# Filler matmuls on TensorE across the outputs, reload, finish and peer stages to hold its clock up

A Trainium2 kernel in raw Bass, reviewed for correctness before it was run.

## The reference

~~~python
import math
import jax, jax.numpy as jnp
from jax import lax
import numpy as np
D_MODEL = 1024
BATCH = 1
SEQ = 512
DEPTH = 2
CTX_LEN = 256
GRID_W = 64
DEEPNORM_ALPHA = (2.0 * DEPTH) ** 0.25
DEEPNORM_BETA = (8.0 * DEPTH) ** -0.25
LN_EPS = 1e-6
SSD_HEAD_DIM = 64
D_SSD = D_MODEL
SSD_HEADS = D_SSD // SSD_HEAD_DIM
SSD_GROUPS = 4
SSD_HPG = SSD_HEADS // SSD_GROUPS
SSD_STATE = 128
SSD_CHUNK = 128
CONV_W = 5
CONV_CH = D_SSD + 2 * SSD_GROUPS * SSD_STATE
POOL_GROUPS = 4
POOL_CH = D_MODEL // 8
POOL_WINDOWS = (2, 4, 8, 16)
POOL_OUT = D_MODEL // POOL_GROUPS
PEER_HEADS = 8
N_KEYS = 128
N_EXPERTS = N_KEYS * N_KEYS
PEER_TOPK = 16
PEER_QDIM = 256
D_HALF = PEER_QDIM // 2
PEER_BLOCK = 128
COL_B = D_SSD
COL_C = COL_B + SSD_GROUPS * SSD_STATE
COL_DTF = COL_C + SSD_GROUPS * SSD_STATE
COL_DTB = COL_DTF + SSD_HEADS
SCAN_COLS = COL_DTB + SSD_HEADS
COL_Z = SCAN_COLS
COL_POOL = COL_Z + D_SSD
COL_GP = COL_POOL + POOL_GROUPS * POOL_CH
COL_GS = COL_GP + D_MODEL
W_IN_COLS = COL_GS + D_MODEL
kernel_name = "hybrid_pool_ssd_peer_diffusion_block"
def layer_norm(x, g, b):
    xf = x.astype(jnp.float32)
    mu = jnp.mean(xf, axis=-1, keepdims=True)
    var = jnp.mean(jnp.square(xf - mu), axis=-1, keepdims=True)
    return ((xf - mu) * lax.rsqrt(var + LN_EPS) * g + b).astype(x.dtype)
def depthwise_conv(u, w, b):
    out = lax.conv_general_dilated(
        u, w[:, None, :], window_strides=(1,),
        padding=[(CONV_W // 2, CONV_W // 2)],
        dimension_numbers=("NWC", "WIO", "NWC"),
        feature_group_count=u.shape[-1])
    return out + b
def box_mean(u, w):
    L = u.shape[1]
    lo_off = w // 2
    hi_off = w - 1 - lo_off
    uf = u.astype(jnp.float32)
    cs = jnp.concatenate([jnp.zeros_like(uf[:, :1]), jnp.cumsum(uf, axis=1)], axis=1)
    t = jnp.arange(L)
    lo = jnp.maximum(t - lo_off, 0)
    hi = jnp.minimum(t + hi_off, L - 1)
    cnt = (hi - lo + 1).astype(jnp.float32).reshape((1, L) + (1,) * (u.ndim - 2))
    return ((cs[:, hi + 1] - cs[:, lo]) / cnt).astype(u.dtype)
def pool_branch(u, pool_w, pool_scale, on_grid):
    b, L, _ = u.shape
    ug = u.reshape(b, L, POOL_GROUPS, POOL_CH)
    outs = []
    for gi, w in enumerate(POOL_WINDOWS):
        ui = ug[:, :, gi]
        if on_grid:
            rows = L // GRID_W
            grid = box_mean(ui.reshape(b, rows, GRID_W, POOL_CH), w)
            grid = jnp.swapaxes(box_mean(jnp.swapaxes(grid, 1, 2), w), 1, 2)
            pooled = grid.reshape(b, L, POOL_CH)
        else:
            pooled = box_mean(ui, w)
        outs.append(pooled - ui)
    mixed = jnp.stack(outs, axis=2)
    y = jnp.einsum("blgc,gco->blgo", mixed, pool_w).reshape(b, L, D_MODEL)
    return y * pool_scale
def ssd_prepare(proj_scan, conv_w, conv_b):
    b, L, _ = proj_scan.shape
    xbc = jax.nn.silu(depthwise_conv(proj_scan[..., :COL_DTF], conv_w, conv_b))
    xh = xbc[..., :D_SSD].reshape(b, L, SSD_GROUPS, SSD_HPG, SSD_HEAD_DIM)
    bm = xbc[..., COL_B:COL_C].reshape(b, L, SSD_GROUPS, SSD_STATE)
    cm = xbc[..., COL_C:COL_DTF].reshape(b, L, SSD_GROUPS, SSD_STATE)
    dt_f = proj_scan[..., COL_DTF:COL_DTB].reshape(b, L, SSD_GROUPS, SSD_HPG)
    dt_b = proj_scan[..., COL_DTB:SCAN_COLS].reshape(b, L, SSD_GROUPS, SSD_HPG)
    return xh, bm, cm, dt_f, dt_b
def ssd_scan(xh, bm, cm, dt_raw, a_log, dt_bias, h0, reverse, with_output):
    if reverse:
        xh, bm, cm, dt_raw = [jnp.flip(t, 1) for t in (xh, bm, cm, dt_raw)]
    b, L = xh.shape[:2]
    nc = L // SSD_CHUNK
    dt = jax.nn.softplus(dt_raw + dt_bias.reshape(SSD_GROUPS, SSD_HPG))
    a = -jnp.exp(a_log.reshape(SSD_GROUPS, SSD_HPG))
    chunk = lambda t: t.reshape((b, nc, SSD_CHUNK) + t.shape[2:])
    xc, bc, cc, dtc = chunk(xh), chunk(bm), chunk(cm), chunk(dt)
    a_cum = jnp.cumsum(dtc * a, axis=2)
    decay_to_end = jnp.exp(a_cum[:, :, -1:] - a_cum)
    states = jnp.einsum("bcsgn,bcsgrp->bcgrpn", bc, (decay_to_end * dtc)[..., None] * xc)
    chunk_decay = jnp.exp(a_cum[:, :, -1])
    def step(h, inp):
        s, d = inp
        return d[..., None, None] * h + s, h
    h_last, h_in = lax.scan(step, h0, (jnp.moveaxis(states, 1, 0), jnp.moveaxis(chunk_decay, 1, 0)))
    if not with_output:
        return None, h_last
    h_in = jnp.moveaxis(h_in, 0, 1)
    seg = a_cum[:, :, :, None] - a_cum[:, :, None, :]
    lower = (jnp.arange(SSD_CHUNK)[:, None] >= jnp.arange(SSD_CHUNK)[None, :])[None, None, :, :, None, None]
    decay = jnp.exp(jnp.where(lower, seg, -jnp.inf))
    cb = jnp.einsum("bclgn,bcsgn->bclsg", cc, bc)
    wgt = cb[..., None] * decay * dtc[:, :, None]
    y = jnp.einsum("bclsgr,bcsgrp->bclgrp", wgt, xc)
    y = y + jnp.einsum("bclgn,bcgrpn->bclgrp", cc, h_in) * jnp.exp(a_cum)[..., None]
    y = y.reshape(b, L, SSD_GROUPS, SSD_HPG, SSD_HEAD_DIM)
    if reverse:
        y = jnp.flip(y, 1)
    return y, h_last
def bidir_ssd(xh, bm, cm, dt_f, dt_b, a_log, dt_bias, h0_f, h0_b, with_output):
    y_f, h_f = ssd_scan(xh, bm, cm, dt_f, a_log[0], dt_bias[0], h0_f, False, with_output)
    y_b, h_b = ssd_scan(xh, bm, cm, dt_b, a_log[1], dt_bias[1], h0_b, True, with_output)
    y = y_f + y_b if with_output else None
    return y, h_f, h_b
def ssd_finish(y, xh, z, d_skip, norm_g, w_ssd_out):
    b, L = y.shape[:2]
    y = y + d_skip.reshape(SSD_GROUPS, SSD_HPG)[..., None] * xh
    yg = (y.reshape(b, L, D_SSD) * jax.nn.silu(z)).astype(jnp.float32)
    yg = yg.reshape(b, L, SSD_GROUPS, D_SSD // SSD_GROUPS)
    yg = yg * lax.rsqrt(jnp.mean(yg * yg, axis=-1, keepdims=True) + LN_EPS)
    y = (yg.reshape(b, L, D_SSD) * norm_g).astype(z.dtype)
    return y @ w_ssd_out
def mixer_out(proj, y_ssd, xh, d_skip, norm_g, w_ssd_out, pool_w, pool_scale, w_o, on_grid):
    y_pool = pool_branch(proj[..., COL_POOL:COL_GP], pool_w, pool_scale, on_grid)
    y_s = ssd_finish(y_ssd, xh, proj[..., COL_Z:COL_POOL], d_skip, norm_g, w_ssd_out)
    merged = (jax.nn.sigmoid(proj[..., COL_GP:COL_GS]) * y_pool
              + jax.nn.sigmoid(proj[..., COL_GS:W_IN_COLS]) * y_s)
    return merged @ w_o
def peer(h, w_q, sub_keys, u_tab, v_tab):
    b, L, _ = h.shape
    q = (h @ w_q).reshape(b, L, PEER_HEADS, 2, D_HALF)
    scores = jnp.einsum("blhtd,htkd->blhtk", q, sub_keys)
    sv, si = lax.top_k(scores, PEER_TOPK)
    n_cand = PEER_TOPK * PEER_TOPK
    cand_s = (sv[..., 0, :, None] + sv[..., 1, None, :]).reshape(b, L, PEER_HEADS, n_cand)
    cand_i = (si[..., 0, :, None] * N_KEYS + si[..., 1, None, :]).reshape(b, L, PEER_HEADS, n_cand)
    top_s, pos = lax.top_k(cand_s, PEER_TOPK)
    idx = jnp.take_along_axis(cand_i, pos, axis=-1)
    gate = jax.nn.softmax(top_s.astype(jnp.float32), axis=-1).astype(h.dtype)
    n_tok = b * L
    n_sel = PEER_HEADS * PEER_TOPK
    nb = n_tok // PEER_BLOCK
    xb = h.reshape(nb, PEER_BLOCK, D_MODEL)
    ib = idx.reshape(nb, PEER_BLOCK, n_sel)
    gb = gate.reshape(nb, PEER_BLOCK, n_sel)
    def experts(args):
        xt, it, gt = args
        act = jax.nn.gelu(jnp.einsum("tkd,td->tk", u_tab[it], xt))
        return jnp.einsum("tk,tkd->td", gt * act, v_tab[it])
    out = lax.map(experts, (xb, ib, gb))
    return out.reshape(b, L, D_MODEL)
def setup_inputs(seed: int = 0) -> dict:
    key = jax.random.key(seed)
    ks = jax.random.split(key, 24)
    D = D_MODEL
    nrm = lambda k, shape, s: jax.random.normal(k, shape, jnp.float32) * s
    x = nrm(ks[0], (BATCH, SEQ, D), 1.0)
    c = nrm(ks[1], (BATCH, D), 1.0)
    ctx = nrm(ks[2], (BATCH, CTX_LEN, D), 1.0)
    c_ctx = nrm(ks[3], (D,), 1.0)
    w_mod = nrm(ks[4], (DEPTH, D, 6 * D), 0.5 * D ** -0.5)
    b_mod = nrm(ks[5], (DEPTH, 6 * D), 0.01)
    w_in = nrm(ks[6], (DEPTH, D, W_IN_COLS), D ** -0.5)
    conv_w = nrm(ks[7], (DEPTH, CONV_W, CONV_CH), CONV_W ** -0.5)
    conv_b = nrm(ks[8], (DEPTH, CONV_CH), 0.01)
    a_log = jnp.log(jax.random.uniform(ks[9], (DEPTH, 2, SSD_HEADS), jnp.float32, 1.0, 16.0))
    dt0 = jnp.exp(jax.random.uniform(ks[10], (DEPTH, 2, SSD_HEADS), jnp.float32,
                                     math.log(1e-3), math.log(1e-1)))
    dt_bias = dt0 + jnp.log(-jnp.expm1(-dt0))
    d_skip = 1.0 + nrm(ks[11], (DEPTH, SSD_HEADS), 0.1)
    ssd_norm_g = 1.0 + nrm(ks[12], (DEPTH, D_SSD), 0.1)
    w_ssd_out = nrm(ks[13], (DEPTH, D_SSD, D), D_SSD ** -0.5)
    pool_w = nrm(ks[14], (DEPTH, POOL_GROUPS, POOL_CH, POOL_OUT), POOL_CH ** -0.5)
    pool_scale = 1.0 + nrm(ks[15], (DEPTH, D), 0.1)
    w_o = nrm(ks[16], (DEPTH, D, D), DEEPNORM_BETA * D ** -0.5)
    ln_g = 1.0 + nrm(ks[17], (DEPTH, 2, D), 0.1)
    ln_b = nrm(ks[18], (DEPTH, 2, D), 0.01)
    w_q = nrm(ks[19], (DEPTH, D, PEER_HEADS * PEER_QDIM), D ** -0.5)
    sub_keys = nrm(ks[20], (DEPTH, PEER_HEADS, 2, N_KEYS, D_HALF), D_HALF ** -0.5)
    u_tab = nrm(ks[21], (DEPTH, N_EXPERTS, D), D ** -0.5)
    v_tab = nrm(ks[22], (DEPTH, N_EXPERTS, D), DEEPNORM_BETA)
    return {"x": x, "c": c, "ctx": ctx, "c_ctx": c_ctx, "w_mod": w_mod, "b_mod": b_mod,
            "w_in": w_in, "conv_w": conv_w, "conv_b": conv_b, "a_log": a_log, "dt_bias": dt_bias,
            "d_skip": d_skip, "ssd_norm_g": ssd_norm_g, "w_ssd_out": w_ssd_out, "pool_w": pool_w,
            "pool_scale": pool_scale, "w_o": w_o, "ln_g": ln_g, "ln_b": ln_b, "w_q": w_q,
            "sub_keys": sub_keys, "u_tab": u_tab, "v_tab": v_tab}
def reference(x, c, ctx, c_ctx, w_mod, b_mod, w_in, conv_w, conv_b, a_log, dt_bias, d_skip,
              ssd_norm_g, w_ssd_out, pool_w, pool_scale, w_o, ln_g, ln_b, w_q, sub_keys, u_tab, v_tab):
    D = D_MODEL
    silu_c = jax.nn.silu(c)
    silu_cc = jax.nn.silu(c_ctx)
    for l in range(DEPTH):
        last = l == DEPTH - 1
        mod = (silu_c @ w_mod[l] + b_mod[l])[:, None, :]
        sh1, sc1, g1, sh2, sc2, g2 = jnp.split(mod, 6, axis=-1)
        n_ctx_cols = 2 * D if last else 6 * D
        mod_c = silu_cc @ w_mod[l][:, :n_ctx_cols] + b_mod[l][:n_ctx_cols]
        mods_c = jnp.split(mod_c, n_ctx_cols // D)
        hc = ctx * (1 + mods_c[1]) + mods_c[0]
        proj_c = hc @ (w_in[l][:, :SCAN_COLS] if last else w_in[l])
        xh_c, b_c, c_c, dtf_c, dtb_c = ssd_prepare(proj_c[..., :SCAN_COLS], conv_w[l], conv_b[l])
        h0 = jnp.zeros((ctx.shape[0], SSD_GROUPS, SSD_HPG, SSD_HEAD_DIM, SSD_STATE), ctx.dtype)
        y_c, hf_c, hb_c = bidir_ssd(xh_c, b_c, c_c, dtf_c, dtb_c, a_log[l], dt_bias[l], h0, h0, not last)
        h = x * (1 + sc1) + sh1
        proj = h @ w_in[l]
        xh, bm, cm, dtf, dtb = ssd_prepare(proj[..., :SCAN_COLS], conv_w[l], conv_b[l])
        y, _, _ = bidir_ssd(xh, bm, cm, dtf, dtb, a_log[l], dt_bias[l], hf_c, hb_c, True)
        mix = mixer_out(proj, y, xh, d_skip[l], ssd_norm_g[l], w_ssd_out[l], pool_w[l], pool_scale[l],
                        w_o[l], True)
        x = layer_norm(DEEPNORM_ALPHA * x + g1 * mix, ln_g[l, 0], ln_b[l, 0])
        h2 = x * (1 + sc2) + sh2
        x = layer_norm(DEEPNORM_ALPHA * x + g2 * peer(h2, w_q[l], sub_keys[l], u_tab[l], v_tab[l]),
                       ln_g[l, 1], ln_b[l, 1])
        if not last:
            mix_c = mixer_out(proj_c, y_c, xh_c, d_skip[l], ssd_norm_g[l], w_ssd_out[l], pool_w[l],
                              pool_scale[l], w_o[l], False)
            ctx = layer_norm(DEEPNORM_ALPHA * ctx + mods_c[2] * mix_c, ln_g[l, 0], ln_b[l, 0])
            h2c = ctx * (1 + mods_c[4]) + mods_c[3]
            ctx = layer_norm(DEEPNORM_ALPHA * ctx
                             + mods_c[5] * peer(h2c, w_q[l], sub_keys[l], u_tab[l], v_tab[l]),
                             ln_g[l, 1], ln_b[l, 1])
    return x
_drawn_inputs = setup_inputs
def setup_inputs(seed=0):
    import zlib
    import numpy as np
    out = dict(_drawn_inputs(seed))
    spreads = {}
    factors = {'ctx': 8.0,
     'c_ctx': 8.0,
     'b_mod': 4.752,
     'conv_b': 8.0,
     'd_skip': 90.797,
     'ssd_norm_g': 4.957,
     'pool_scale': 4.925}
    for name, (base, spread) in spreads.items():
        noise = np.random.default_rng([zlib.crc32(name.encode()), seed]).standard_normal(out[name].shape)
        drawn = base * np.exp(spread * noise) if base else spread * noise
        out[name] = __import__('jax').numpy.asarray(drawn.astype(out[name].dtype))
    for name, factor in factors.items():
        out[name] = (out[name] * factor).astype(out[name].dtype)
    return out
~~~

## The kernel before

This version passed the check below.

Parts that the change does not touch are left out, as marked.

~~~python
from contextlib import ExitStack
import numpy as np
import concourse.bass as bass
from concourse import mybir
F32 = mybir.dt.float32
U32 = mybir.dt.uint32
F32R = mybir.dt.float32r
ALU = mybir.AluOpType
ACT = mybir.ActivationFunctionType
AX_X = mybir.AxisListType.X
LATENT, CONTEXT = 0, 1
P = 128
D = 1024
KT = D // P
DEPTH = 2
SEQ, CTX_LEN, GRID_W = 512, 256, 64
ALPHA = (2.0 * DEPTH) ** 0.25
EPS = 1e-6
HEADS, HEAD_DIM, GROUPS = 16, 64, 4
HPG = HEADS // GROUPS
GW = HPG * HEAD_DIM
CONV_W = 5
SCAN_TILES = 16
X_TILES, B_TILES = 8, 4
POOL_WINDOWS = (2, 4, 8, 16)
PEER_HEADS, N_KEYS, TOPK = 8, 128, 16
N_EXPERTS = N_KEYS * N_KEYS
COL_DT, COL_Z = 2048, 2080
COL_POOL = COL_Z + D
BANK = 512
WIDE = 256
PC_CONV, PC_BIAS, PC_SCALE, PC_NORM, PC_N = 0, 80, 96, 104, 112
HR_ALOG, HR_BIAS, HR_SKIP, HR_N = 0, 32, 64, 80
W_SCAN, W_Z, W_POOL, W_GP, W_GS, W_SSD, W_O, W_Q, W_MOD = 0, 8, 12, 14, 18, 22, 26, 30, 38
N_MOD = 6 * D // WIDE
N_WIDE = W_MOD + N_MOD
WIDE_SLOTS = 3
HI_SLOTS = 2
YT = (6, 7, 0, 1)
HALVES = (slice(0, KT // 2), slice(KT // 2, KT))
SBUF_FREE = 16512
RING = 8
NJ = 2
QUAD = P // NJ
RANKS = 16 // NJ
PAD = 8
NEG = -3.0e38
A_HT, A_XTOK, A_BT, A_CT, A_BTOK, A_ZS, A_HIN, A_SCR, A_ROWS = 0, 4096, 8192, 10240, 12288, 14336, 18432, 24576, 32000
A_TMP = A_HIN + 4096
A_NORM = A_SCR + 2048
ARENA = A_ROWS + PC_N + HR_N + KT * 32 + 16 + 4 * 288 + 480 - 200
PRE_WORDS = {2: 7200 + 96, 4: 512 + 64 + 16 + 96 + 256}
PRE_BLOCKS = {2: 22, 4: 6}
class Bag:
    pass
class Signal:
    def __init__(self, k, name):
        self.sem = k.ctx.enter_context(k.nc.semaphore(name))
# ... lines 59 to 63 left out
def setup(nc, ctx, io):
# ... lines 65 to 98 left out
    k.ps = ctx.enter_context(nc.psum_tensor("banks", [P, 8, BANK], F32))
# ... lines 100 to 227 left out
    unit = unit or k.nc.gpsimd
    for n in range(k.next_cut, last + 1):
        for half, rows in enumerate(HALVES):
            engine.wait_ge(k.wide_rounded.sem, 2 * (n - k.cut0) + half + 1)
            unit.tensor_tensor(k.wide_lo[:, n % WIDE_SLOTS, rows], k.wide[:, n % WIDE_SLOTS, rows],
                               k.wide_hi[:, n % HI_SLOTS, rows].bitcast(F32), ALU.subtract) \
                .then_inc(k.wide_cut.sem, 1)
    k.next_cut = max(k.next_cut, last + 1)
def take_wide(k, pe, n):
    if n > k.taken:
        k.taken, k.second_half = n, 2 * (n - k.cut0) + 2
        pe.wait_ge(k.wide_cut.sem, k.second_half - 1)
    return k.wide_hi[:, n % HI_SLOTS], k.wide_lo[:, n % WIDE_SLOTS]
def signal_used(k, matmul):
    if k.used_up:
        matmul.then_inc(k.wide_used.sem, k.used_up)
        k.used_up = 0
def finish_used(k, pe):
    if k.used_up:
        pe.drain().then_inc(k.wide_used.sem, k.used_up)
        k.used_up = 0
def product(k, pe, out, lhs, rhs, ready=None):
    nc = k.nc
    for kt in range(KT):
        if ready:
            ready(kt)
        if kt == KT // 2 and k.second_half:
            pe.wait_ge(k.wide_cut.sem, k.second_half)
            k.second_half = 0
        (lh, ll), (rh, rl) = lhs(kt), rhs(kt)
        signal_used(k, nc.tensor.matmul(out, lh, rh, start=(kt == 0), stop=False))
        nc.tensor.matmul(out, lh, rl, start=False, stop=False)
        last = nc.tensor.matmul(out, ll, rh, start=False, stop=(kt == KT - 1))
    return last
def turn_tokens(k, pe, NT, tb):
    for kt in range(KT):
        if kt >= 2:
            pe.wait_ge(k.h_hi.sem, k.h_hi.at(kt - 1))
        for t in range(NT):
            last = k.nc.tensor.transpose(k.ps[:, kt % 2, t * P:(t + 1) * P],
                                         k.res[:, tb + t, kt * P:(kt + 1) * P], k.ident[:])
        last.then_inc(k.xt_ready.sem, 1)
def modulate(k, act, v, T):
# ... lines 271 to 284 left out
def stage_mods(k):
# ... lines 286 to 291 left out
    with nc.Block() as block:
        @block.sync
        def _(sp):
# ... lines 295 to 298 left out
            load_wides(k, sp, n_blk)
            for dst, src in ((k.ident[:], io["ident"]), (k.tri[:], io["tri"]), (k.iota[:], io["iota"]),
                             (k.fold[:], io["fold"])):
                sp.dma_start(dst, src).then_inc(k.loaded.sem, 16)
# ... lines 303 to 309 left out
        def _(act):
            act.wait_ge(k.cols_loaded.sem, 16)
            act.wait_ge(k.consts_set.sem, 1)
            nc.scalar.activation(k.csil[:, :, 0:2], cvec, ACT.Silu).then_inc(k.h_ready.sem, 1)
            for i in range(mods.count + 1):
                mods.take(act, i)
        @block.gpsimd
# ... lines 317 to 321 left out
        def _(pe):
            pe.wait_ge(k.h_ready.sem, 1)
            pe.wait_ge(k.bias_loaded.sem, 16)
            for i in range(mods.count + 1):
                mods.multiply(pe, i)
            finish_used(k, pe)
# ... lines 328 to 333 left out
def more_mods(k, layer, first, rows, parts, w0, rounds, per, alone=False):
# ... lines 335 to 337 left out
    parts = parts.rearrange("p (a c) -> p a c", a=2)
    span, count = per * WIDE, rounds * per
    bank = (lambda i: 7) if alone else (lambda i: 6 + i % 2)
    def load(sp, r):
        cut = slice(first * WIDE + r * span, first * WIDE + (r + 1) * span)
# ... lines 343 to 349 left out
    def multiply(pe, i):
        if i < count:
            n = w0 + i
            pe.wait_ge(k.wide_landed[n % WIDE_SLOTS].sem, 16 * (n // WIDE_SLOTS + 1))
            if i >= 2 and not alone:
                pe.wait_ge(k.mod_used.sem, used0 + i - 1)
            for kt in range(KT):
                q = kt % 4
                last = nc.tensor.matmul(k.ps[32 * q:32 * q + 32, bank(i), 0:WIDE], k.csil[:, kt],
                                        k.wide[:, n % WIDE_SLOTS, kt], start=(kt < 4), stop=(kt >= 4))
                signal_used(k, last)
# ... lines 361 to 364 left out
    def combine(pe, i):
# ... lines 366 to 369 left out
        pe.wait_ge(k.mod_moved.sem, moved0 + i + 1)
        out = k.ps[0:2, bank(i), WIDE:2 * WIDE]
        nc.tensor.matmul(out, k.pick[:], parts[:, i % 2], start=True, stop=False)
        nc.tensor.matmul(out, k.ones[0:1, 0:2], rows[0:1, (i % per) * WIDE:(i % per + 1) * WIDE], start=False, stop=True) \
# ... lines 374 to 378 left out
    def move(act, i):
        if i < count:
            act.wait_ge(k.mod_parts.sem, parts0 + i + 1)
            if i >= 2:
                act.wait_ge(k.mod_ready.sem, ready0 + i - 1)
            nc.scalar.copy(parts[:, i % 2], k.ps[:, bank(i), 0:WIDE]).then_inc(k.mod_moved.sem, 1)
    def copy_out(act, last):
        act.wait_ge(k.mod_ready.sem, ready0 + last + 1)
        nc.scalar.copy(rows[0:2, (last % per) * WIDE:(last % per + 1) * WIDE], k.ps[0:2, bank(last), WIDE:2 * WIDE]) \
            .then_inc(k.mod_used.sem, 1)
    def done(sp):
        sp.wait_ge(k.mod_kept.sem, kept0 + 16 * rounds)
    m = Bag()
    m.load, m.keep, m.multiply, m.take, m.done, m.count = load, keep, multiply, take, done, count
    m.combine, m.move, m.copy_out = combine, move, copy_out
    for x in (k.mod_ready, k.mod_used, k.mod_parts, k.mod_moved):
        x.advance(count)
    for x in (k.mod_bias, k.mod_kept):
        x.advance(16 * rounds)
    k.cut0, k.next_round, k.next_cut = k.cut0 + count, k.next_round + count, k.next_cut + count
    return m
def mixer_views(k):
# ... lines 401 to 417 left out
def stage_project(k, layer, stream, w0, full):
    nc, io = k.nc, k.io
    T = SEQ if stream == 0 else CTX_LEN
# ... lines 421 to 600 left out
    return w0 + n_wide
def decay_steps(k, v, NT, bank):
    nc = k.nc
    nt = slice(0, NT)
# ... lines 605 to 652 left out
def stage_states(k, layer, stream, w0=None, rows=True, mod_layer=0, first=0, count=0):
    nc, io = k.nc, k.io
    T = SEQ if stream == 0 else CTX_LEN
    NT = T // P
# ... lines 657 to 667 left out
    with nc.Block() as block:
# ... lines 669 to 710 left out
        def _(act):
            if rows:
                act.wait_ge(k.cum_turned.sem, k.cum_turned.at(1))
                nc.scalar.copy(cum_rows, k.ps[0:32, 0, 0:T].rearrange("p (t c) -> p t c", t=NT)).then_inc(k.cum_moved.sem, 1)
            for i in range(mods.count + 1 if mods else 0):
                mods.take(act, i)
        @block.tensor
        def _(pe):
            if rows:
                for t in range(NT):
                    last = nc.tensor.transpose(k.ps[0:32, 0, t * P:(t + 1) * P], v.cum[:, t, 0:32], k.ident[:])
                last.then_inc(k.cum_turned.sem, 1)
            for i in range(2 if mods else 0):
                mods.multiply(pe, i)
            for n, (d, t, o) in enumerate(steps):
# ... lines 726 to 732 left out
                last.then_inc(k.state_ready.sem, 1)
                for i in range(2 + each * n, 2 + each * (n + 1) if n < len(steps) - 1 else mods.count + 1) if mods else ():
                    mods.multiply(pe, i)
            if mods:
# ... lines 737 to 739 left out
    if rows:
        k.cum_turned.advance(1)
        k.cum_moved.advance(1)
        k.cum_kept.advance(16)
    return w0 + mods.count if mods else None
def stage_outputs(k, stream, squares_here, w0, mod_layer, first, count):
    nc, io = k.nc, k.io
    T = SEQ if stream == 0 else CTX_LEN
    NT = T // P
# ... lines 749 to 764 left out
    Y, INT, CB = (0, 2), 4, 6
    row0 = [x.base for x in k.sums_landed]
    gates = k.gates[:].rearrange("p a c -> p (a c)")
    mods = more_mods(k, mod_layer, first, gates[:, 4096 - count * WIDE:4096], k.arena[:, A_BTOK:A_BTOK + 512],
                     w0, 1, count, alone=True)
    turns = {4 * i: i for i in range(count)}
    turns[len(units) - 1] = count
    with nc.Block() as block:
        @block.gpsimd
# ... lines 774 to 784 left out
        def _(sp):
            mods.load(sp, 0)
            for n, (t, d, g) in enumerate(units):
# ... lines 788 to 792 left out
                sp.dma_start(cum_rows[:, n % 4].rearrange("p h c -> p (h c)"),
                             io["cum"][t, h0:h0 + HPG].rearrange("h c -> (h c)").unsqueeze(0).to_broadcast([P, HPG * P])) \
                    .then_inc(k.sums_landed[n % 4].sem, 16)
            load_wides(k, sp, w0 + count + WIDE_SLOTS)
            mods.keep(sp, 0)
            mods.done(sp)
        @block.tensor
        def _(pe):
# ... lines 801 to 821 left out
            for n, (t, d, g) in enumerate(units):
                if d == 1 and g == 0 and t + 1 < NT:
                    both(t + 1)
                if g == 3 - d and (t, d) in inters:
                    i = inters.index((t, d))
                    if i >= 1:
                        pe.wait_ge(k.inter_read.sem, k.inter_read.at(i))
                    o = order(d, t)
                    h_in = k.hfin[:, d] if o == 0 else v.hin[:, d, o - 1]
                    for gg in range(GROUPS):
                        last = nc.tensor.matmul(k.ps[:, INT + gg // 2, (gg % 2) * GW:(gg % 2 + 1) * GW],
                                                v.CT[:, gg, t * P:(t + 1) * P], h_in[:, gg * GW:(gg + 1) * GW],
                                                start=True, stop=True)
                    last.then_inc(k.inter_ready.sem, 1)
                if n in turns:
                    i = turns[n]
                    if i >= 1:
                        mods.combine(pe, i - 1)
                    mods.multiply(pe, i)
                    if i == count:
                        finish_used(k, pe)
                intra(n)
        @block.scalar
        def _(act):
            def squares(t):
                act.wait_ge(k.gated.sem, k.gated.at(t + 1))
                for g in range(GROUPS):
                    nc.scalar.activation(sq, v.zs[:, t, g * GW:(g + 1) * GW], ACT.Square,
                                         accum_out=ss[:, t, g:g + 1])
                    act.drain()
            for n, (t, d, g) in enumerate(units):
                if n in turns and turns[n] >= 1:
                    i = turns[n]
                    mods.move(act, i - 1)
                    if i >= 2:
                        mods.copy_out(act, i - 2)
                act.wait_ge(k.sums_landed[n % 4].sem, row0[n % 4] + 16 * (n // 4 + 1))
                if n >= 4:
                    tt, dd, gg = units[n - 4]
                    if (dd, gg) == (1, GROUPS - 1):
                        act.wait_ge(k.y_ready.sem, k.y_ready.at(tt + 1))
                    else:
                        act.wait_ge(k.group_summed.sem, k.group_summed.at(n - 3 - tt))
                for h in range(HPG):
# ... lines 866 to 870 left out
                nc.scalar.activation(m_buf[:, n % 4], m_buf[:, n % 4], ACT.Exp, scale=-1.0) \
                    .then_inc(k.decay_ready.sem, 1)
                if squares_here and (d, g) == (1, GROUPS - 1) and t >= 1:
                    squares(t - 1)
            mods.copy_out(act, count - 1)
            if squares_here:
                squares(NT - 1)
        @block.vector
        def _(dve):
# ... lines 880 to 893 left out
            def add_inter(t, d):
                if (t, d) in inters:
                    i = inters.index((t, d))
                    dve.wait_ge(k.inter_ready.sem, k.inter_ready.at(i + 1))
                    dve.drain()
                    nc.vector.tensor_tensor(heads(ytmp), heads(k.ps[:, INT:INT + 2].rearrange("p a b -> p (a b)")),
                                            bc(v.eac[:, t, d * 16:d * 16 + 16], [P, HEADS, HEAD_DIM]), ALU.mult) \
                        .then_inc(k.inter_read.sem, 1)
# ... lines 902 to 941 left out
    for x in (k.inter_ready, k.inter_read):
        x.advance(len(inters))
    return w0 + count
def norm_sums(k, dve, row, stats):
    nc = k.nc
# ... lines 947 to 971 left out
def stage_merge(k, layer, stream, w0):
    nc, io = k.nc, k.io
    T = SEQ if stream == 0 else CTX_LEN
    NT, tb = T // P, (2 if stream == 0 else 0)
    grid = stream == 0
    ROWS, COLS = (SEQ // GRID_W, GRID_W) if grid else (1, CTX_LEN)
# ... lines 978 to 989 left out
    SW = COLS + 2 * PAD
# ... lines 991 to 1254 left out
def stage_reload(k, layer):
    nc, io = k.nc, k.io
    NT, ROWS, COLS = SEQ // P, SEQ // GRID_W, GRID_W
# ... lines 1258 to 1261 left out
    SW = COLS + 2 * PAD
# ... lines 1263 to 1272 left out
    X, B, C, Z = (k.reloaded[i].base for i in range(4))
    with nc.Block() as block:
# ... lines 1275 to 1297 left out
        def _(pe):
            def mix(m):
                pe.wait_ge(k.mixed_ready.sem, k.mixed_ready.at(m // 2 + 1))
                if m >= 2:
                    pe.wait_ge(k.part_ready.sem, k.part_ready.at(m - 1))
                nc.tensor.matmul(k.ps[:, 4 + m % 2], pool_w[:, m // 2, (m % 2) * P:(m % 2 + 1) * P],
                                 mixed[:, m // 2], start=True, stop=True).then_inc(k.yp_proj.sem, 1)
            for m in range(X_TILES + B_TILES):
                if m == 0:
                    pe.wait_ge(k.reloaded[0].sem, X + 16 * X_TILES)
                if m == X_TILES:
                    pe.wait_ge(k.reloaded[1].sem, B + 16 * B_TILES)
                src = tiles[:, m] if m < X_TILES else v.BT[:, m - X_TILES]
                if m >= 4:
                    pe.wait_ge(k.turn_copied.sem, k.turn_copied.at(m - 3))
                for t in range(NT):
                    last = nc.tensor.transpose(k.ps[:, m % 4, t * P:(t + 1) * P], src[:, t * P:(t + 1) * P], k.ident[:])
                last.then_inc(k.turned.sem, 1)
            for g in range(4):
                if g == 0:
                    decay.sums(pe)
                mix(2 * g)
                mix(2 * g + 1)
        @block.scalar
        def _(act):
            decay.logs(act)
            for m in range(X_TILES + B_TILES):
                act.wait_ge(k.turned.sem, k.turned.at(m + 1))
                dst = (v.xtok[:, :, m * P:(m + 1) * P] if m < X_TILES
                       else v.Btok[:, :, (m - X_TILES) * P:(m - X_TILES + 1) * P])
                nc.scalar.copy(dst, k.ps[:, m % 4].rearrange("p (t c) -> p t c", c=P)).then_inc(k.turn_copied.sem, 1)
            decay.decays(act)
        @block.vector
        def _(dve):
            nc.vector.memset(pa, 0.0)
            nc.vector.memset(ra, 0.0)
            def join(m):
                if m == 0:
                    dve.wait_ge(k.reloaded[3].sem, Z + 128)
                dve.wait_ge(k.yp_proj.sem, k.yp_proj.at(m + 1))
                if m >= 2:
                    dve.wait_ge(k.part_kept[m % 2].sem, k.part_kept[m % 2].at(16 * (m // 2)))
                nc.vector.scalar_tensor_tensor(part[:, m % 2], k.ps[:, 4 + m % 2], v.pcols[:, PC_SCALE + m:PC_SCALE + m + 1],
                                               sig[:, m], ALU.mult, ALU.mult).then_inc(k.part_ready.sem, 1)
            decay.biased(dve)
# ... lines 1343 to 1364 left out
def box_means(k, dve, plane, win, ROWS, COLS, across, down, icnt, tmp):
# ... lines 1366 to 1370 left out
    dve.drain()
    def widen(bufs, count, axis_cut):
        src, w, step = bufs[0], 2, 0
        while True:
            extra = (win - w) // 2
            lo, n = PAD - extra, count + 2 * extra
            left, right = (1, 0) if w == 2 else (w // 4, w // 4)
            dst = bufs[1 + step % 2]
# ... lines 1379 to 1391 left out
def stage_finish(k, layer, w0):
# ... lines 1393 to 1406 left out
    yT = lambda kt, cut=slice(0, T): (k.act_a[:, kt, cut], k.act_b[:, kt, cut])
    mT = lambda kt, cut: (k.act_c[:, kt, cut], k.act_e[:, kt, cut])
    cols = lambda w, m: (lambda kt: tuple(part[:, kt, (m % 2) * P:(m % 2 + 1) * P] for part in w))
    n_wide = 8
    mods = io["mods"][layer, LATENT]
    P0, G0 = k.reloaded[0].base, k.reloaded[1].base
    with nc.Block() as block:
        @block.sync
        def _(sp):
            for m in range(8):
                sp.dma_start(merged[:, m], io["pre_part"][m]).then_inc(k.reloaded[0].sem, 16)
            for m in range(8):
                sp.dma_start(sgs[:, m], io["pre_gs"][m]).then_inc(k.reloaded[1].sem, 16)
            for dst, src in ((g1row, mods[2 * D:3 * D]), (lng, io["ln_g"][layer, 0]), (lnb, io["ln_b"][layer, 0])):
                sp.dma_start(dst, src.unsqueeze(0).to_broadcast([P, D])).then_inc(k.loaded.sem, 16)
            sp.dma_start(k.nextmod[:], mods[3 * D:5 * D].rearrange("(a t p) -> p a t", a=2, p=P),
                         allow_slow_non_contiguous=True).then_inc(k.cols_loaded.sem, 16)
            load_wides(k, sp, w0 + n_wide + WIDE_SLOTS)
            sp.wait_ge(k.loaded.sem, ld + 48)
        @block.tensor
        def _(pe):
            for kt in range(KT):
                if kt >= 4:
                    pe.wait_ge(k.yt_copied.sem, k.yt_copied.at(kt - 3))
                for t in range(NT):
                    if kt == 0:
                        pe.wait_ge(k.yn_ready.sem, k.yn_ready.at(t + 1))
                    last = nc.tensor.transpose(k.ps[:, YT[kt % 4], t * P:(t + 1) * P],
                                               v.zs[:, t, kt * P:(kt + 1) * P], k.ident[:])
                last.then_inc(k.yt_turned.sem, 1)
            for m in range(8):
                w = take_wide(k, pe, w0 + m // 2)
                if m >= 2:
                    pe.wait_ge(k.merged1.sem, k.merged1.at(m - 1))
                product(k, pe, k.ps[:, 2 + m % 2, 0:T], cols(w, m), yT,
                        ready=(lambda kt: pe.wait_ge(k.yt_copied.sem, k.yt_copied.at(kt + 1))) if m == 0 else None) \
                    .then_inc(k.ys_proj.sem, 1)
                if m % 2 == 1:
                    k.used_up += 1
                if m == 7:
                    finish_used(k, pe)
            for n, (quarter, t) in enumerate(output_order(NT)):
                w = take_wide(k, pe, w0 + 4 + quarter)
# ... lines 1450 to 1574 left out
def chooser(k, layer, v):
# ... lines 1576 to 1665 left out
    def masks_of(pool, u):
        pool.wait_ge(k.gate_copied.sem, b0["gate_copied"] + u + 1)
        if u >= 1:
            pool.wait_ge(k.lhs_ready.sem, b0["lhs_ready"] + RANKS * u)
        shape = [P, TOPK, QUAD]
        nc.gpsimd.tensor_tensor(masks, k.fold[:].unsqueeze(1).to_broadcast(shape),
# ... lines 1672 to 1687 left out
def stage_peer(k, layer, stream, w0, last_stage, ahead=False):
    nc, io = k.nc, k.io
    T = SEQ if stream == 0 else CTX_LEN
# ... lines 1691 to 1697 left out
    UNITS = NT * PEER_HEADS
    SEL = UNITS * TOPK
    GROUPS_N = SEL // NJ
    M = 2 * PEER_HEADS
    N_BLOCKS = PEER_HEADS + (PRE_BLOCKS[NT] if ahead else 0)
# ... lines 1703 to 1705 left out
    AN = AT // P
# ... lines 1707 to 1709 left out
    HEAD = 4
    passes = ([(m, 0, 1) for m in range(HEAD)] + [(m, 0, NT) for m in (HEAD, HEAD + 1)]
              + [(m, 1, NT) for m in range(HEAD)] + [(m, 0, NT) for m in range(HEAD + 2, M)])
    N = len(passes)
    need = lambda u: 2 * u + 2 if u < 2 else max(i for i, x in enumerate(passes) if x[0] // 2 == u % PEER_HEADS) + 1
    FIRST, REST, STEP = 6.0, 8.0, 2.0 * NT
    PROJ = max(REST + STEP, FIRST + 11.0) + 0.5
# ... lines 1717 to 1719 left out
    ROW = 2.6
    dot_at = lambda g: FIRST + 22.0 + ROW * g
    PRE, ITEM = proj_at(N) + 8.0, (8.0 if short else 13.0)
# ... lines 1723 to 1725 left out
    PRE_SCAN = X_TILES + B_TILES if short else SCAN_TILES
    Z_ITEMS, FIRST_Z = 8, 1 + PRE_SCAN
    ITEMS = FIRST_Z if short else FIRST_Z + Z_ITEMS + 20
# ... lines 1729 to 1735 left out
    if back:
        b = back_views(v)
        decay = decay_steps(k, b, AN, 6)
        BACK = dot_at(((NT - 1) * PEER_HEADS + 2) * TOPK) + 4.0
        BACK_M = X_TILES + B_TILES
        back_at, round_at = (lambda m: BACK + 8.0 * m), (lambda r: BACK + 8.0 * BACK_M + 10.0 * r)
        rounds = [(d, g) for d in range(2) for g in range(GROUPS)]
    with nc.Block() as block:
# ... lines 1744 to 1826 left out
        def _(dve):
# ... lines 1828 to 1901 left out
            def retrieve():
# ... lines 1903 to 1916 left out
                for u in range(UNITS):
                    t = u // PEER_HEADS
                    for n in range(TOPK):
# ... lines 1920 to 1940 left out
                        if n == 9 and u + 2 < UNITS:
                            c.best_pairs(dve, u + 2)
                        if n == 12 and u + 2 < UNITS:
                            c.weigh(dve, u + 2)
                    if u % PEER_HEADS == 1 and t >= 1:
# ... lines 1946 to 1949 left out
        def _(act):
# ... lines 1951 to 1978 left out
            def project():
# ... lines 1980 to 1994 left out
                for e in range(ITEMS):
                    yield item_at(e + 1) + 0.5
                    act.wait_ge(k.pre["proj"].sem, pre0["proj"] + e + 1)
                    bank = k.ps[:, 5 + e % 2, 0:AT]
                    z = e - FIRST_Z
                    if z >= 0 and e >= FIRST_Z + 1:
                        act.wait_ge(k.pre_kept[keep_of(e)].sem, kept0[keep_of(e)] + 16 * kept_before(e))
                    if e == 0:
                        nc.scalar.copy(v.stage[:, 0, 0:AN * 32], bank[:, 0:AN * 32]).then_inc(k.pre["out"].sem, 1)
                        act.drain().then_inc(k.pre["evac"].sem, 1)
                    elif z < 0:
# ... lines 2006 to 2008 left out
                        if m >= 2:
                            act.wait_ge(k.pre["conv"].sem, pre0["conv"] + m - 1)
                        nc.scalar.copy(v.upad[:, m % 2, 2:2 + AT], bank).then_inc(k.pre["evac"].sem, 1)
                        yield item_at(e + 1) + 8.0
                        smooth(m)
                    else:
                        kind = ACT.Silu if z < Z_ITEMS else ACT.Copy if z < Z_ITEMS + 4 else ACT.Sigmoid
                        nc.scalar.activation(v.stage[:, e % 2], bank, kind).then_inc(k.pre["out"].sem, 1)
                        act.drain().then_inc(k.pre["evac"].sem, 1)
            def states():
# ... lines 2019 to 2033 left out
            def copies(t):
                for j in range(NJ):
                    for half in range(2):
# ... lines 2037 to 2039 left out
                        if t >= 1:
                            act.wait_ge(k.dots.sem, b0["dots"] + t * PEER_HEADS * RANKS)
                        nc.scalar.copy(k.copies[:, j, half * BANK:(half + 1) * BANK],
                                       k.ps[:, 4 + (n % 2 if t and two_banks else 0)]).then_inc(k.copy_ready.sem, 1)
            def retrieve():
# ... lines 2045 to 2050 left out
                c.softmax(act, 1)
                for u in range(UNITS):
                    t = u // PEER_HEADS
                    for q in range(RANKS):
                        g = u * RANKS + q
                        yield dot_at(2 * g + 1) + 1.4
                        act.wait_ge(k.dots.sem, b0["dots"] + g + 1)
# ... lines 2058 to 2067 left out
                        last.then_inc(k.lhs_ready.sem, 1)
                        if q == 2 and u + 1 < UNITS:
                            c.take_gates(act, u + 1)
                        if q == 5 and u + 2 < UNITS:
                            c.softmax(act, u + 2)
                    if u % PEER_HEADS == PEER_HEADS - 1 and t + 1 < NT:
                        yield from copies(t + 1)
                    if u % PEER_HEADS == 1 and t >= 1:
                        norm_root(k, act, c.stats, late + t - 1)
                norm_root(k, act, c.stats, late + NT - 1)
            weave(queries(), retrieve(), *([project()] if ahead else []), *([states()] if back else []))
        @block.tensor
        def _(pe):
            def queries():
                def score(i):
                    m, lo, hi = passes[i]
                    pe.wait_ge(k.q_copied.sem, nth(k.q_copied, i + 1))
                    if i >= 2:
                        pe.wait_ge(k.s_copied.sem, nth(k.s_copied, i - 1))
                    for t in range(lo, hi):
                        last = nc.tensor.matmul(k.ps[:, 5 + i % 2, t * P:(t + 1) * P],
                                                v.qT[:, i % 2, t * P:(t + 1) * P], v.keys[:, m], start=True, stop=True)
                    last.then_inc(k.s_proj.sem, 1)
                yield 0.0
                for kt in range(KT):
                    last = nc.tensor.transpose(k.ps[:, 2 + kt // 4, kt % 4 * P:(kt % 4 + 1) * P],
                                               k.res[:, tb, kt * P:(kt + 1) * P], k.ident[:])
                    if kt % 4 == 3:
                        last.then_inc(k.xt_ready.sem, 1)
                for i, (m, lo, hi) in enumerate(passes):
                    between = i > HEAD and score_at(i - 1) < proj_at(i)
                    if between:
                        yield score_at(i - 1)
                        score(i - 1)
                    yield proj_at(i)
                    n = w0 + m // 2
                    cut = slice(lo * P, hi * P)
                    if m % 2 == 0 and lo == 0:
                        pe.wait_ge(k.wide_landed[n % WIDE_SLOTS].sem, 16 * (n // WIDE_SLOTS + 1))
                    if i == 0:
                        pe.wait_ge(k.h_ready.sem, nth(k.h_ready, KT))
                    if i == HEAD:
                        pe.wait_ge(k.h_ready.sem, nth(k.h_ready, 2 * KT))
                    if i >= 2:
                        pe.wait_ge(k.q_copied.sem, nth(k.q_copied, i - 1))
                    for kt in range(KT):
                        if i >= HEAD and kt and kt % 2 == 0:
                            yield proj_at(i) + lasts(i) / KT * kt
                        if kt == 4 and i > HEAD and not between:
                            yield score_at(i - 1)
                            score(i - 1)
# ... lines 2119 to 2135 left out
                    if i == HEAD - 1:
                        for kt in range(KT):
# ... lines 2138 to 2142 left out
                            for t in range(1, NT):
                                last = nc.tensor.transpose(k.ps[:, kt % 2, (t - 1) * P:t * P],
                                                           k.res[:, tb + t, kt * P:(kt + 1) * P], k.ident[:])
                            last.then_inc(k.xt_ready.sem, 1)
                finish_used(k, pe)
                yield score_at(N - 1)
                score(N - 1)
            def project():
                yield PRE
                pe.wait_ge(k.s_copied.sem, nth(k.s_copied, N))
                for kt in range(KT):
# ... lines 2154 to 2156 left out
                    for t in range(AN):
                        last = nc.tensor.transpose(k.ps[:, 5 + kt % 2, t * P:(t + 1) * P],
                                                   k.res[:, ab + t, kt * P:(kt + 1) * P], k.ident[:])
                    last.then_inc(k.pre["turn"].sem, 1)
                yield item_at(0)
# ... lines 2162 to 2199 left out
            def states():
                yield BACK
                pe.wait_ge(k.copy_ready.sem, k.copy_ready.at(2 * NJ * NT))
                for m in range(BACK_M):
# ... lines 2204 to 2207 left out
                    for t in range(AN):
                        last = nc.tensor.transpose(k.ps[:, 4 + m % 2, t * P:(t + 1) * P], v.acc[:, m % 2, t * P:(t + 1) * P],
                                                   k.ident[:])
                    last.then_inc(k.turned.sem, 1)
                    if m == 1:
# ... lines 2213 to 2224 left out
            def copies(t):
# ... lines 2226 to 2229 left out
                for j in range(NJ):
                    for half in range(2):
# ... lines 2232 to 2237 left out
                        for quarter in range(4):
                            tokens = slice(t * P + j * QUAD, t * P + (j + 1) * QUAD)
                            for q in range(NJ):
                                last = nc.tensor.matmul(
                                    k.ps[q * QUAD:(q + 1) * QUAD, 4 + (n % 2 if t and two_banks else 0), quarter * P:(quarter + 1) * P],
                                    v.h2T[:, half * 4 + quarter, tokens], k.ident[:], start=True, stop=True)
                        last.then_inc(k.copy_proj.sem, 1)
            def retrieve():
                yield FIRST + 11.0
                c.spread(pe, 0)
                yield from copies(0)
                for u in range(UNITS):
                    t = u // PEER_HEADS
                    a = 2 * (t % 2)
                    first, final = u % PEER_HEADS == 0, u % PEER_HEADS == PEER_HEADS - 1
                    if first and t == 1:
                        pe.wait_ge(k.q_copied.sem, nth(k.q_copied, N))
                    if first and t >= 2:
                        pe.wait_ge(k.acc_read.sem, k.acc_read.at(t - 1))
                    for q in range(RANKS):
                        g = u * RANKS + q
                        yield dot_at(2 * g + 1) + 2.4
                        pe.wait_ge(k.lhs_ready.sem, b0["lhs_ready"] + g + 1)
                        for half in range(2):
                            for j in range(NJ):
                                mm = nc.tensor.matmul(
                                    k.ps[j * QUAD:(j + 1) * QUAD, a + half], v.lhs[:, g % 4, j],
                                    v.ring[:, (g * NJ + j) % RING, D + half * BANK:D + (half + 1) * BANK],
                                    start=(first and q == 0), stop=(final and q == RANKS - 1), skip_group_check=True)
                        mm.then_inc(k.slot_free.sem, 1)
                        if q == 0 and u + 1 < UNITS:
                            c.spread(pe, u + 1)
                    if final:
                        pe.drain().then_inc(k.acc_ready.sem, 1)
                        if t + 1 < NT:
                            yield from copies(t + 1)
            weave(queries(), retrieve(), *([project()] if ahead else []), *([states()] if back else []))
    k.loaded.advance(64)
    if ahead:
        k.dt_parts.advance(1)
        k.dt_moved.advance(1)
        k.cols_loaded.advance(48)
        k.consts_set.advance(1)
        for i in range(4):
            k.pre_kept[i].advance(16 * sum(1 for e in range(ITEMS) if keep_of(e) == i))
        for name, count in (("turn", KT), ("h", KT), ("proj", ITEMS), ("evac", ITEMS), ("pad", 1), ("conv", PRE_SCAN),
                            ("out", ITEMS)):
            k.pre[name].advance(count)
    if back:
        k.back_in.advance(32)
        for x in k.back_landed:
            x.advance(8 * BACK_M)
# ... lines 2290 to 2299 left out
    for name in ("top_ready", "soft_done", "picked", "matched", "chosen", "spread", "idx_ready", "gate_copied",
                 "masks_ready"):
        k.sig[name].advance(UNITS)
    for x in (k.dots, k.lhs_ready, k.slot_free):
        x.advance(GROUPS_N)
# ... lines 2305 to 2313 left out
def build(nc, io):
    with ExitStack() as ctx:
# ... lines 2316 to 2325 left out
        w = stage_project(k, 0, CONTEXT, w, True)
        w = stage_states(k, 0, CONTEXT, w, mod_layer=0, first=8, count=12)
        w = stage_outputs(k, CONTEXT, False, w, 0, 20, 4)
        w = stage_merge(k, 0, CONTEXT, w)
        w = stage_peer(k, 0, CONTEXT, w, False, ahead=True)
        stage_reload(k, 0)
        w = stage_states(k, 0, LATENT, w, mod_layer=1, first=0, count=8)
        w = stage_outputs(k, LATENT, True, w, 1, 8, 8)
        w = stage_finish(k, 0, w)
# ... lines 2335 to 2347 left out
def kernel(x, c, ctx, c_ctx, w_mod, b_mod, w_in, conv_w, conv_b, a_log, dt_bias, d_skip,
# ... lines 2349 to 2351 left out
    A = np.asarray
# ... lines 2353 to 2365 left out
    arrays = {
# ... lines 2367 to 2376 left out
        "experts": np.concatenate([A(u_tab), A(v_tab)], axis=2).reshape(DEPTH * N_EXPERTS, 2 * D),
        "ident": np.eye(P, dtype=np.float32),
        "tri": np.stack([tri, tri.T], axis=1),
        "pick": np.tile(np.eye(32, 2, dtype=np.float32), (4, 1)),
        "fold": np.tile(np.eye(QUAD, dtype=np.float32), (NJ, 1)),
        "iota": np.tile(np.arange(TOPK, dtype=np.float32), (P, 1)),
# ... lines 2383 to 2387 left out
    for name, a in arrays.items():
        arrays[name] = np.ascontiguousarray(a)
        io[name] = nc.dram_tensor(f"in_{name}", a.shape, F32, kind="ExternalInput").ap()
    io["mods"] = nc.dram_tensor("mod_rows", (DEPTH, 2, 6 * D), F32, kind="Internal").ap()
    for name, tiles in (("pre_scan", SCAN_TILES), ("pre_z", 8), ("pre_pool", 4), ("pre_gp", 8), ("pre_gs", 8), ("pre_part", 8)):
        io[name] = nc.dram_tensor(name, (tiles, P, SEQ), F32, kind="Internal").ap()
    io["cum"] = nc.dram_tensor("cum_rows", (4, 32, P), F32, kind="Internal").ap()
    io["pre_dt"] = nc.dram_tensor("pre_dt", (P, P), F32, kind="Internal").ap()
    io["out"] = nc.dram_tensor("out_x", (SEQ, D), F32, kind="ExternalOutput").ap()
# ... lines 2397 to 2400 left out
~~~

## The change

TensorE halves its clock after a few microseconds of idling, so the first real matmuls after a gap run slowly. A helper, `keep_busy`, issues identity-by-identity matmuls into a PSUM bank that is meant to be spare, and their results are never read. Calls are placed where TensorE would otherwise wait: at the start and end of `stage_outputs`, the end of `stage_reload`, the start of `stage_finish`, and near the start and end of `stage_peer`. No value or semaphore count is meant to change.

~~~diff
--- before.py
+++ after.py
@@ -245,8 +245,11 @@
 def finish_used(k, pe):
     if k.used_up:
         pe.drain().then_inc(k.wide_used.sem, k.used_up)
         k.used_up = 0
+def keep_busy(k, bank, count):
+    for _ in range(count):
+        k.nc.tensor.matmul(k.ps[:, bank, 0:P], k.ident[:], k.ident[:], start=True, stop=True)
 def product(k, pe, out, lhs, rhs, ready=None):
     nc = k.nc
     for kt in range(KT):
         if ready:
@@ -839,9 +842,13 @@
                         mods.combine(pe, i - 1)
                     mods.multiply(pe, i)
                     if i == count:
                         finish_used(k, pe)
+                if n == 0:
+                    keep_busy(k, INT + 1, 28)
                 intra(n)
+            if squares_here:
+                keep_busy(k, INT + 1, 20)
         @block.scalar
         def _(act):
             def squares(t):
                 act.wait_ge(k.gated.sem, k.gated.at(t + 1))
@@ -1317,8 +1324,9 @@
                 if g == 0:
                     decay.sums(pe)
                 mix(2 * g)
                 mix(2 * g + 1)
+            keep_busy(k, 7, 8)
         @block.scalar
         def _(act):
             decay.logs(act)
             for m in range(X_TILES + B_TILES):
@@ -1424,8 +1432,9 @@
             load_wides(k, sp, w0 + n_wide + WIDE_SLOTS)
             sp.wait_ge(k.loaded.sem, ld + 48)
         @block.tensor
         def _(pe):
+            keep_busy(k, 5, 16)
             for kt in range(KT):
                 if kt >= 4:
                     pe.wait_ge(k.yt_copied.sem, k.yt_copied.at(kt - 3))
                 for t in range(NT):
@@ -2093,8 +2102,9 @@
                     last = nc.tensor.transpose(k.ps[:, 2 + kt // 4, kt % 4 * P:(kt % 4 + 1) * P],
                                                k.res[:, tb, kt * P:(kt + 1) * P], k.ident[:])
                     if kt % 4 == 3:
                         last.then_inc(k.xt_ready.sem, 1)
+                keep_busy(k, 6, 8)
                 for i, (m, lo, hi) in enumerate(passes):
                     between = i > HEAD and score_at(i - 1) < proj_at(i)
                     if between:
                         yield score_at(i - 1)
@@ -2264,8 +2274,10 @@
                                     k.ps[j * QUAD:(j + 1) * QUAD, a + half], v.lhs[:, g % 4, j],
                                     v.ring[:, (g * NJ + j) % RING, D + half * BANK:D + (half + 1) * BANK],
                                     start=(first and q == 0), stop=(final and q == RANKS - 1), skip_group_check=True)
                         mm.then_inc(k.slot_free.sem, 1)
+                        if u == UNITS - 1 and RANKS // 2 <= q < RANKS - 1:
+                            keep_busy(k, 6, 5)
                         if q == 0 and u + 1 < UNITS:
                             c.spread(pe, u + 1)
                     if final:
                         pe.drain().then_inc(k.acc_ready.sem, 1)
~~~

## The check

The check is the build for the chip, then a run in the instruction-level simulator with its race detector on. The run must end, and the outputs must be finite and agree with the reference within bounds. The ways it can end:

A. it passes
B. a data race: two accesses to the same memory (SBUF, PSUM or DRAM) that nothing orders, a PSUM bank conflict among them
C. a semaphore race: a wait that different increments can meet, or an increment or clear that is not ordered with a wait and can change what the wait sees
D. deadlock or hang: instructions wait on each other for ever, whether the build finds the cycle, the simulator stops, or the run times out
E. NaN or inf turns up in an output or on the way
F. wrong values: finite, but they differ from the reference by more than the check allows
G. a read of memory that was never written or still holds another tile's data, or an access out of bounds
H. the build refuses the kernel: no space, an operand or instruction that the hardware rules do not allow, or a check of the builder such as low-precision accumulation
I. the chip stops the program with an error

## The review, before the run

`keep_busy` writes `k.ps[:, bank, 0:P]` with `start=True, stop=True` and carries no wait and no increment. No semaphore count changes, so a new deadlock or semaphore race is unlikely. The operands are the fp32 `k.ident`, written once in `stage_mods` and already used as a moving operand in `copies`. The output is 128 fp32 columns inside one bank. Shape, dtype and initialisation are fine.

The open question at each site is who else uses the bank. A `start=True` matmul clears the written-bits of the whole bank on each 32-partition quadrant its output touches, as the Trainium skill's PSUM page states. Another engine's access to that bank must be ordered against it even at different columns.

**`stage_outputs`, n == 0, bank 5.** The first inter product comes at `g == 3 - d`, so not before n = 3, and TensorE itself issues it later in order. VectorE reads banks 4 and 5 only after `inter_ready`. Safe.

**`stage_outputs`, after the loop, bank 5, latent only.** This place deserves the least trust.
- For latent, `h_in = k.hfin[:, d] if o == 0` suggests every (t, d) has an inter product, (3, 1) included.
- With NT = 4 there are 32 units. TensorE issues the inter product of (3, 1) at n = 30, runs `intra(30)` and `intra(31)`, then writes bank 5 twenty times.
- VectorE reads `k.ps[:, INT:INT + 2]` in `add_inter(3, 1)` and only then increments `inter_read`.
- TensorE waits on `inter_read` only before the next inter product (`if i >= 1: pe.wait_ge(k.inter_read.sem, ...)`). None follows the last one, and the filler adds no such wait.
- The remaining possible order is through `intra(31)`. It helps only if VectorE runs `add_inter(3, 1)` before preparing unit 31's weights, in a loop that is not shown. Weights first and inter afterwards is the natural order for feeding TensorE, and it leaves the read and the write unordered.
- At n = 31 `mods.combine` waits on ScalarE's `mod_moved`. That says nothing about VectorE's inter read.

**`stage_peer`, last unit, bank 6.** RANKS is 8, so q = 4, 5, 6 each add five matmuls.
- Bank 6 also serves `score`, `project` (`5 + e % 2`) and the decay sums (bank 6).
- The scores end early.
- `states` begins at `BACK`, in unit 2 of the last tile. It lasts about 12 × 8 + 8 × 10 = 176 on the static clock. The filler begins about 234 after that unit starts, so it clears.
- The context call with `ahead=True` is tight. It has 1 + 16 + 8 + 20 = 45 items at 13.0, or 585, starting after `proj_at(N) + 8.0`. The filler falls near 678, 683 and 688, and retrieval ends near 694.
- Item 43 uses bank 6. If the items end much after 689, the filler meets ScalarE's read of item 43 or breaks its open accumulation.
- If they end earlier, TensorE's `lhs_ready` wait orders the earlier ScalarE reads. The hidden `proj_at` and `item_at` decide this.

**`stage_peer`, start, bank 6.** The first other user is `score(1)`, issued later by TensorE in order. Safe.

**`stage_reload`, end, bank 7.** Transposes use banks 0 to 3 and `mix` uses 4 and 5. `decay_steps` takes a bank that is not shown here, and ScalarE runs `decay.decays(act)` late. Bank 6 would be safe. Bank 7 might race with the filler, depending on what orders its readers.

**`stage_finish`, start, bank 5.** `YT` is 6, 7, 0, 1 and the first eight products use 2 and 3. Any later output in bank 5 is written by TensorE in order. The previous stage's reads are behind the block boundary, assuming that it synchronises the engines. Safe.

Numerics change only if a live bank is overwritten. The filler's own output is finite and never read as data. Consecutive TensorE writes to one region follow the in-order pattern that `product` already relies on.

The end of `stage_outputs` overwrites a bank that has a VectorE reader, with no visible wait on `inter_read`. That outweighs the sites that look clean.

Chances: A 36%, B 49%, C 1%, D 1%, E 1%, F 8%, G 1%, H 2%, I 1%.

Forecast: B.

## The result

The version failed with a data race.

~~~text
PsumBankConflict: PSUM bank conflict (core 0): PE WRITE(banks) and the earlier DVE READ(banks) both use PSUM bank 5, partitions 0-31, and nothing orders them: the earlier instruction is DVE instruction #1468 and engine PE is only synchronized with DVE instructions through #1467. Two engines may not access one 2048-byte PSUM bank within the same 32-partition quadrant at the same time, reads included and whether or not their bytes overlap (here partitions 0-127 on DVE and 0-127 on PE): the bank is one single-ported RAM per partition and the hardware does not arbitrate. On trn2 the NEFF runs to completion and NRT reports TRAINIUM_NC_ERROR_TYPE_PSUM_COLLISION (NRT_EXEC_COMPLETED_WITH_ERR, code 1004), a colliding read can return corrupted data and a colliding Activation or DVE write is mostly dropped; measured for every pairing of a PE write, an Activation read or write and a DVE read or write in one block, clean across quadrants and across banks. Order the two with a semaphore wait, or put them on different banks. (neuron-cc's scheduler fences such pairs, in a pass concourse does not run; Tile serializes the accesses to each PSUM bank.)
Prior Instruction I-11254 : DVE TensorTensor out=[dt.float32@arena_65_set+30720:[[33896, 128], [1, 1024]]] in=[dt.float32@banks_set+2048:[[4096, 128], [1, 1024]], dt.float32@arena_65_set+32960:[[33896, 128], [1, 16], [0, 64]]] op=AluOpType.mult  update:S[inter_read]++1
Current Instruction I-10760 :  PE Matmult out=[dt.float32@banks_set+2560:[[4096, 128], [1, 128]]] in=[dt.float32@identity_56_set:[[128, 128], [1, 128]], dt.float32@identity_56_set:[[128, 128], [1, 128]]] start_tensor_calc=True stop_tensor_calc=True tile_size=(128, 128) tile_position=(0, 0) 
~~~

## The repair

A later version passed the same check. Against the failing version:

~~~diff
--- before.py
+++ after.py
@@ -841,19 +841,19 @@
                     if i >= 1:
                         mods.combine(pe, i - 1)
                     mods.multiply(pe, i)
                     if i == count:
                         finish_used(k, pe)
                 if n == 0:
                     keep_busy(k, INT + 1, 28)
                 intra(n)
             if squares_here:
-                keep_busy(k, INT + 1, 20)
+                keep_busy(k, CB, 20)
         @block.scalar
         def _(act):
             def squares(t):
                 act.wait_ge(k.gated.sem, k.gated.at(t + 1))
                 for g in range(GROUPS):
                     nc.scalar.activation(sq, v.zs[:, t, g * GW:(g + 1) * GW], ACT.Square,
                                          accum_out=ss[:, t, g:g + 1])
                     act.drain()
             for n, (t, d, g) in enumerate(units):
@@ -1427,19 +1427,19 @@
                 sp.dma_start(sgs[:, m], io["pre_gs"][m]).then_inc(k.reloaded[1].sem, 16)
             for dst, src in ((g1row, mods[2 * D:3 * D]), (lng, io["ln_g"][layer, 0]), (lnb, io["ln_b"][layer, 0])):
                 sp.dma_start(dst, src.unsqueeze(0).to_broadcast([P, D])).then_inc(k.loaded.sem, 16)
             sp.dma_start(k.nextmod[:], mods[3 * D:5 * D].rearrange("(a t p) -> p a t", a=2, p=P),
                          allow_slow_non_contiguous=True).then_inc(k.cols_loaded.sem, 16)
             load_wides(k, sp, w0 + n_wide + WIDE_SLOTS)
             sp.wait_ge(k.loaded.sem, ld + 48)
         @block.tensor
         def _(pe):
-            keep_busy(k, 5, 16)
+            keep_busy(k, 6, 16)
             for kt in range(KT):
                 if kt >= 4:
                     pe.wait_ge(k.yt_copied.sem, k.yt_copied.at(kt - 3))
                 for t in range(NT):
                     if kt == 0:
                         pe.wait_ge(k.yn_ready.sem, k.yn_ready.at(t + 1))
                     last = nc.tensor.transpose(k.ps[:, YT[kt % 4], t * P:(t + 1) * P],
                                                v.zs[:, t, kt * P:(kt + 1) * P], k.ident[:])
                 last.then_inc(k.yt_turned.sem, 1)
~~~

## Which parts matter

Each of these was run through the same check:

- only the part of the repair at lines 850 to 850 (from `keep_busy(k, INT + 1, 20)`) of the failing version: passed the check
- only the part of the repair at lines 1436 to 1436 (from `keep_busy(k, 5, 16)`) of the failing version: failed with a data race, as before

## Why

**The faulty line.** It is `keep_busy(k, INT + 1, 20)`, placed after the unit loop in TensorE's part of `stage_outputs` under `if squares_here:`. With `INT` equal to 4, it writes `k.ps[:, 5, 0:P]` twenty times and waits on nothing.

Bank 5 is not spare there. The inter products fill `k.ps[:, INT + gg // 2, ...]`, so groups 2 and 3 lie in bank 5. VectorE reads both banks in `add_inter` through `k.ps[:, INT:INT + 2]` and then increments `inter_read`.

**Why only the last read is exposed.** TensorE waits with `pe.wait_ge(k.inter_read.sem, k.inter_read.at(i))` only before the next inter product, and only for `i >= 1`. Each inter product therefore waits for the read of the one before it. No inter product follows the last one, so nothing in the visible code makes TensorE wait for its read. Before the change this was harmless, because in TensorE's part of this block nothing that used bank 5 followed the loop.

**How the message matches.**
- The prior instruction reads `banks_set+2048` for 1024 elements. With 512 elements to a bank, these are banks 4 and 5. It carries `update:S[inter_read]++1` and multiplies by a 16-value operand broadcast over 64, so it is the multiply in `add_inter`.
- The current instruction writes `banks_set+2560`, the start of bank 5, with the identity as both operands. It is a filler matmul.
- TensorE is synchronised through VectorE #1467 and the read is #1468. The last thing TensorE waited for from VectorE therefore precedes the read. This fits a wait in `intra` on weights produced before `add_inter`, but those lines are left out.

**Which filler it is.** Three calls wrote bank 5. The one at n = 0 precedes every inter product of its block in TensorE's own order. It therefore also precedes this block's reads, which wait on `inter_ready`. The other two are the one after the loop and the one in `stage_finish`, and the runs of parts decide between them. Changing only line 850 passed. Changing only line 1436 failed with a data race as before. The instruction numbers agree if numbering follows tracing: the PE instruction I-10760 is below the DVE instruction I-11254, as when one block traces its tensor part before its vector part. A matmul of the later `stage_finish` would have a higher number.

**What the repair does.** `keep_busy(k, CB, 20)` moves the filler to bank 6, away from the unordered read. This cures the fault rather than hiding it: the filler's result is never used, and no filler of this block then writes bank 5 after the last inter product. In the passing run the race detector reported no unordered access to bank 6 at that point. The code that uses `CB` is left out, so the exact ordering there is not visible.

Another repair would put `pe.wait_ge(k.inter_read.sem, k.inter_read.at(len(inters)))` before the filler (not run). It would keep bank 5 but leave TensorE idle until that read is done, which works against the filler.

**What has nothing to do with it.** Moving the `stage_finish` filler from bank 5 to bank 6 is not needed for this check. With line 850 alone changed, that filler stayed on bank 5 and the run passed. The same run also clears the unchanged fillers in `stage_reload`, in `stage_peer` and at n = 0.

**Not settled.** The evidence does not show whether the read and the write overlapped in simulated time.

## On a chip

Yes, if the two accesses overlap or the filler arrives first. The tool message and the Trainium skill's PSUM page say that a TensorE write and a VectorE read of one bank and quadrant at the same time raise a collision error (status 1004), and that the read can return wrong data. By the code, a filler that lands before the read also replaces the first 128 columns of bank 5 with identity values; how often the timing would bring this about on a chip is not shown.

## The review in hindsight

The review was right, and it named the exact place: "This place deserves the least trust." The deciding step was to look for the wait that would order the last read. It quoted the only visible wait on `inter_read`, noted "None follows the last one, and the filler adds no such wait", and then asked what other path could order the two.

It found one candidate, `intra(31)`, and judged that VectorE would do "Weights first and inter afterwards". The message, with TensorE synchronised through #1467 and the read at #1468, fits that guess.

Its other open worries, bank 7 in `stage_reload` and bank 6 in the last unit of `stage_peer`, hung on lines left out. The run with only line 850 changed found no fault in either. No real flaw shows in the argument.

## What to carry to other kernels

When dummy work is added to an engine, treat its scratch bank as a real write: list every access that another engine makes to that bank, before and after, and any accumulation still open in it, and find the wait that orders each against the new write, the last read included. A wait placed before the next producer does not cover the last read (the last few, with deeper buffering), so code appended after a pipelined loop gets no protection against that read from it. Results that nobody uses do not make the write harmless, since a PSUM conflict is judged by bank and quadrant. Look for a bank on which every such access is already ordered and no accumulation is open, or add the missing wait.
